# Mixture-of-experts MLP: fp32 weight loads on the sync queue with on-chip casts, TensorE transposes of x, and a reworked load and compute schedule

A Trainium2 kernel in Tile, reviewed for correctness before it was run.

## The reference

~~~python
import numpy as np
def setup_inputs():
    n_experts, capacity, hidden, expert_hidden = 8, 256, 512, 2048
    return {
        "x": np.random.randn(n_experts, capacity, hidden).astype(np.float32),
        "w1": np.random.randn(n_experts, hidden, expert_hidden).astype(np.float32),
        "w2": np.random.randn(n_experts, expert_hidden, hidden).astype(np.float32),
        "b1": np.random.randn(n_experts, expert_hidden).astype(np.float32),
        "b2": np.random.randn(n_experts, hidden).astype(np.float32),
    }
def reference(x: np.ndarray, w1: np.ndarray, w2: np.ndarray,
              b1: np.ndarray, b2: np.ndarray) -> np.ndarray:
    h = np.matmul(x, w1) + b1[:, np.newaxis, :]
    h = np.maximum(h, 0)
    return (np.matmul(h, w2) + b2[:, np.newaxis, :]).astype(np.float32)
import numpy as _np_drawn
_drawn = setup_inputs
def setup_inputs():
    _np_drawn.random.seed(5911908)
    return _drawn()
~~~

## The kernel before

This version passed the check below.

~~~python
from contextlib import ExitStack
import concourse.bass as bass
import concourse.tile as tile
from concourse import bass_utils, mybir
from concourse._compat import with_exitstack
@with_exitstack
def kernel_body(
    ctx: ExitStack,
    tc: tile.TileContext,
    x: bass.AP,
    w1: bass.AP,
    w2: bass.AP,
    b1: bass.AP,
    b2: bass.AP,
    out: bass.AP,
):
    nc = tc.nc
    fp32 = mybir.dt.float32
    fp16 = mybir.dt.float16
    E, T, H = x.shape
    M = w1.shape[2]
    P = 128
    nTB = T // P
    nKC = H // P
    nJ = M // P
    B = 32
    nB = P // B
    LAG = 3
    REUSED = {E - 2: 2, E - 1: 3}
    LATE = range(E - 2)
    PARTS = {E - 2: ((0, 25, False), (25, 121, True), (121, 128, False))}
    nXF32 = 2
    X_LOADS = {2: 2, 4: 4}
    def ordered(ins):
        return tc.keep_in_program_order(ins)
    singles = ctx.enter_context(tc.tile_pool(name="singles", bufs=1))
    w1_pool = ctx.enter_context(tc.tile_pool(name="w1", bufs=3))
    w2_pool = ctx.enter_context(tc.tile_pool(name="w2", bufs=3))
    w2t_pool = ctx.enter_context(tc.tile_pool(name="w2t", bufs=1))
    x_pool = ctx.enter_context(tc.tile_pool(name="xp", bufs=1))
    xT_pool = ctx.enter_context(tc.tile_pool(name="xTp", bufs=2))
    hT_pool = ctx.enter_context(tc.tile_pool(name="hT", bufs=LAG + 1))
    out_pool = ctx.enter_context(tc.tile_pool(name="outp", bufs=E - 2))
    psum_h = ctx.enter_context(tc.tile_pool(name="psum_h", bufs=3, space=bass.MemoryType.PSUM))
    psum_o = ctx.enter_context(tc.tile_pool(name="psum_o", bufs=2, space=bass.MemoryType.PSUM))
    ones1 = singles.tile([1, P], fp16)
    b2_sb = singles.tile([1, E * H], fp16)
    b1_rows = singles.tile([E * nB, M // nB], fp32)
    b1T = singles.tile([P, nJ * B + nB - 1], fp32)
    x16 = [None] * E
    xT = [None] * E
    w1_sb = [None] * E
    w2_sb = [None] * E
    hT = [None] * E
    results = []
    pending = {}
    def load_x(first, n):
        R = n * T // P
        t = x_pool.tile([P, R, H], fp16, tag=f"x{first}", name=f"x{first}")
        ordered(nc.gpsimd.dma_start(
            out=t, in_=x[first : first + n].rearrange("e (p r) h -> (e p) r h", r=R)
        ))
        for i in range(n):
            x16[first + i] = (t, i * (P // n), R)
    def load_w1(e):
        w1_sb[e] = w1_pool.tile([P, nKC, M], fp16, tag="w1", name="w1sb")
        ordered(nc.gpsimd.dma_start(
            out=w1_sb[e], in_=w1[e].rearrange("(p kc) m -> p kc m", kc=nKC)
        ))
    def load_w2(e):
        src = w2[e].rearrange("(p j) h -> p j h", j=nJ)
        w2_sb[e] = []
        t = w2_pool.tile([P, nJ, H], fp16, tag="w2", name="w2sb")
        ordered(nc.gpsimd.dma_start(out=t, in_=src))
        w2_sb[e].append((0, nJ, t))
    def load_w2_piece(e, lo, hi):
        t = w2t_pool.tile([P, hi - lo, H], fp16, tag=f"w2_{lo}", name=f"w2_{lo}")
        src = w2[e].rearrange("(p j) h -> p j h", j=nJ)
        ordered(nc.gpsimd.dma_start(out=t, in_=src[:, lo:hi, :]))
        if w2_sb[e] is None:
            w2_sb[e] = []
        w2_sb[e].append((lo, hi, t))
    def transposes(e):
        t, p0, R = x16[e]
        n = R // nTB
        xT[e] = xT_pool.tile([P, nKC, T], fp16, tag="xT", name="xT")
        for g in range(T // R // B):
            src = t[p0 + B * g : p0 + B * (g + 1)]
            for b in range(nB):
                block = src[:, :, b * (H // nB) : (b + 1) * (H // nB)].rearrange(
                    "p (n tb) (i kc) -> p tb kc n i", tb=nTB, kc=nKC)
                out = xT[e][b * B : (b + 1) * B].rearrange(
                    "p kc (tb g i n) -> p tb g kc n i", tb=nTB, i=B, n=n)
                if n == 1:
                    nc.vector.transpose(out=out[:, :, g, :, 0, :], in_=block[:, :, :, 0, :])
                    continue
                for tb in range(nTB):
                    nc.vector.transpose(out=out[:, tb, g], in_=block[:, tb])
    def first_product(e):
        hT[e] = hT_pool.tile([P, nJ, T], fp16, tag="hT", name="hT")
        for j in range(nJ):
            bias_at = j * B + e * nB + nB - 1
            ph = psum_h.tile([P, T], fp32, tag="ph", name="ph")
            for kc in range(nKC):
                ordered(nc.tensor.matmul(
                    out=ph,
                    lhsT=w1_sb[e][:, kc, :].rearrange("p (q j) -> p q j", j=nJ)[:, :, j],
                    rhs=xT[e][:, kc, :],
                    start=(kc == 0),
                    stop=(kc == nKC - 1),
                ))
            nc.scalar.activation(
                out=hT[e][:, j, :],
                in_=ph,
                func=mybir.ActivationFunctionType.Relu,
                bias=b1T[:, bias_at : bias_at + 1],
                scale=1.0,
            )
            if j == nJ // 2 and e + 1 < E:
                transposes(e + 1)
    def flush(e):
        dst, src = pending.pop(e)
        ordered(nc.gpsimd.dma_start(out=dst, in_=src))
    def store(e, po):
        if e in REUSED:
            out_sb = results[REUSED[e]]
        else:
            results.append(out_pool.tile([P, nTB, H], fp32, tag="out", name="out"))
            out_sb = results[e]
        nc.vector.tensor_copy(out=out_sb[:, 0, :], in_=po[0])
        nc.scalar.copy(out=out_sb[:, 1, :], in_=po[1])
        dst = out[e].rearrange("(p tb) h -> p tb h", tb=nTB)
        if e in LATE:
            pending[e] = (dst, out_sb)
            return
        for p0, p1, scalar in PARTS.get(e, ((0, P, False),)):
            (nc.scalar if scalar else nc.sync).dma_start(out=dst[p0:p1], in_=out_sb[p0:p1])
    def second_product(e):
        po = []
        for tb in range(nTB):
            t = psum_o.tile([P, H], fp32, tag=f"po{tb}", name=f"po{tb}")
            po.append(t)
            ordered(nc.tensor.matmul(
                out=t, lhsT=ones1, rhs=b2_sb[0:1, e * H : (e + 1) * H], start=True, stop=False,
            ))
        for lo, hi, t in w2_sb[e]:
            for tb in range(nTB):
                for j in range(lo, hi):
                    ordered(nc.tensor.matmul(
                        out=po[tb],
                        lhsT=hT[e][:, j, tb * P : (tb + 1) * P],
                        rhs=t[:, j - lo, :],
                        start=False,
                        stop=(j == nJ - 1),
                    ))
        store(e, po)
    x32 = []
    for e in range(nXF32):
        x32.append(out_pool.tile([P, nTB, H], fp32, tag="out", name="x32"))
        nc.sync.dma_start(out=x32[e], in_=x[e].rearrange("(p tb) h -> p tb h", tb=nTB))
    load_w1(0)
    ordered(nc.gpsimd.dma_start(
        out=b2_sb,
        in_=b2.rearrange("e h -> (e h)").rearrange("(o f) -> o f", o=1),
    ))
    ordered(nc.gpsimd.dma_start(out=b1_rows, in_=b1.rearrange("e (b i) -> (e b) i", b=nB)))
    nc.vector.memset(ones1, 1.0)
    for e in range(nXF32):
        t = x_pool.tile([P, nTB, H], fp16, tag=f"x{e}", name=f"x{e}")
        nc.vector.tensor_copy(out=t, in_=x32[e])
        x16[e] = (t, 0, nTB)
        if e == 0:
            transposes(e)
    for b in range(nB):
        nc.vector.transpose(
            out=b1T[b * B : (b + 1) * B, nB - 1 - b : nB - 1 - b + nJ * B],
            in_=b1_rows.rearrange("r (i j) -> r j i", j=nJ),
        )
    ring = []
    for s in range(1, E + LAG - 1):
        if s < E:
            if s in X_LOADS:
                ring.append((s - 2, load_x, (s, X_LOADS[s])))
            ring.append((s - 2, load_w1, (s,)))
        if s >= LAG:
            ring.append((s - 2, load_w2, (s - LAG,)))
    for lo, hi in ((0, 8), (8, 12), (12, 16)):
        ring.append((0, load_w2_piece, (E - 1, lo, hi)))
    for e in LATE:
        ring.append((e + LAG + 1, flush, (e,)))
    for s in range(E + LAG):
        while ring and ring[0][0] <= s:
            _, put, args = ring.pop(0)
            put(*args)
        if s < E:
            first_product(s)
        if s >= LAG:
            second_product(s - LAG)
    assert not ring and not pending
_INS = ['x', 'w1', 'w2', 'b1', 'b2']
_OUTS = [((8, 256, 512), 'float32')]
def kernel(**inputs):
    import numpy as _np
    import concourse.bacc as _bacc
    import concourse.tile as _tile
    from concourse import mybir as _mybir
    from concourse.bass_utils import run_bass_kernel_spmd as _run
    nc = _bacc.Bacc("TRN2", target_bir_lowering=False, num_devices=1)
    arrays, args = {}, []
    for name in _INS:
        a = _np.ascontiguousarray(inputs[name])
        if a.dtype.kind in "iu":
            a = a.astype(_np.int64)
        arrays[f"in_{name}_dram"] = a
        args.append(nc.dram_tensor(f"in_{name}_dram", a.shape, _mybir.dt.from_np(a.dtype), kind="ExternalInput").ap())
    for i, (shape, dtype) in enumerate(_OUTS):
        dt = _mybir.dt.from_np(_np.dtype(dtype))
        args.append(nc.dram_tensor(f"out_{i}_dram", shape, dt, kind="ExternalOutput").ap())
    with _tile.TileContext(nc) as tc:
        kernel_body(tc, *args)
    r = _run(nc, [arrays], core_ids=[0])
    got = tuple(r.results[0][f"out_{i}_dram"] for i in range(len(_OUTS)))
    return got[0]
~~~

## The change

The rewrite moves the weight and activation loads from casting DMAs on the GpSimd queue to plain fp32 DMAs on the sync queue, which land in a two-slot staging pool, with VectorE casting them to fp16. The x blocks are transposed on TensorE through an identity into one PSUM bank instead of by 32x32 VectorE transposes. A single `loads` list drives both the prefetch, two entries ahead, and the compute order, so that each expert's second product follows the next expert's first. Almost every instruction is kept in program order, and the results stay in SBUF until all stores are issued at the end.

~~~diff
--- before.py
+++ after.py
@@ -2,8 +2,9 @@
 import concourse.bass as bass
 import concourse.tile as tile
 from concourse import bass_utils, mybir
 from concourse._compat import with_exitstack
+from concourse.masks import make_identity
 @with_exitstack
 def kernel_body(
     ctx: ExitStack,
     tc: tile.TileContext,
@@ -24,180 +25,168 @@
     nKC = H // P
     nJ = M // P
     B = 32
     nB = P // B
-    LAG = 3
-    REUSED = {E - 2: 2, E - 1: 3}
-    LATE = range(E - 2)
-    PARTS = {E - 2: ((0, 25, False), (25, 121, True), (121, 128, False))}
-    nXF32 = 2
-    X_LOADS = {2: 2, 4: 4}
-    def ordered(ins):
+    nX0 = 2
+    CAST = 2048
+    def o(ins):
         return tc.keep_in_program_order(ins)
     singles = ctx.enter_context(tc.tile_pool(name="singles", bufs=1))
-    w1_pool = ctx.enter_context(tc.tile_pool(name="w1", bufs=3))
-    w2_pool = ctx.enter_context(tc.tile_pool(name="w2", bufs=3))
-    w2t_pool = ctx.enter_context(tc.tile_pool(name="w2t", bufs=1))
-    x_pool = ctx.enter_context(tc.tile_pool(name="xp", bufs=1))
+    raw_pool = ctx.enter_context(tc.tile_pool(name="raw", bufs=2))
+    w_pool = ctx.enter_context(tc.tile_pool(name="w", bufs=3))
     xT_pool = ctx.enter_context(tc.tile_pool(name="xTp", bufs=2))
-    hT_pool = ctx.enter_context(tc.tile_pool(name="hT", bufs=LAG + 1))
-    out_pool = ctx.enter_context(tc.tile_pool(name="outp", bufs=E - 2))
+    hT_pool = ctx.enter_context(tc.tile_pool(name="hT", bufs=2))
+    out_pool = ctx.enter_context(tc.tile_pool(name="outp", bufs=E))
     psum_h = ctx.enter_context(tc.tile_pool(name="psum_h", bufs=3, space=bass.MemoryType.PSUM))
     psum_o = ctx.enter_context(tc.tile_pool(name="psum_o", bufs=2, space=bass.MemoryType.PSUM))
+    psum_x = ctx.enter_context(tc.tile_pool(name="psum_x", bufs=1, space=bass.MemoryType.PSUM))
     ones1 = singles.tile([1, P], fp16)
+    ident = singles.tile([P, P], fp16)
     b2_sb = singles.tile([1, E * H], fp16)
     b1_rows = singles.tile([E * nB, M // nB], fp32)
     b1T = singles.tile([P, nJ * B + nB - 1], fp32)
-    x16 = [None] * E
-    xT = [None] * E
-    w1_sb = [None] * E
-    w2_sb = [None] * E
-    hT = [None] * E
-    results = []
-    pending = {}
-    def load_x(first, n):
-        R = n * T // P
-        t = x_pool.tile([P, R, H], fp16, tag=f"x{first}", name=f"x{first}")
-        ordered(nc.gpsimd.dma_start(
-            out=t, in_=x[first : first + n].rearrange("e (p r) h -> (e p) r h", r=R)
-        ))
-        for i in range(n):
-            x16[first + i] = (t, i * (P // n), R)
-    def load_w1(e):
-        w1_sb[e] = w1_pool.tile([P, nKC, M], fp16, tag="w1", name="w1sb")
-        ordered(nc.gpsimd.dma_start(
-            out=w1_sb[e], in_=w1[e].rearrange("(p kc) m -> p kc m", kc=nKC)
-        ))
-    def load_w2(e):
-        src = w2[e].rearrange("(p j) h -> p j h", j=nJ)
-        w2_sb[e] = []
-        t = w2_pool.tile([P, nJ, H], fp16, tag="w2", name="w2sb")
-        ordered(nc.gpsimd.dma_start(out=t, in_=src))
-        w2_sb[e].append((0, nJ, t))
-    def load_w2_piece(e, lo, hi):
-        t = w2t_pool.tile([P, hi - lo, H], fp16, tag=f"w2_{lo}", name=f"w2_{lo}")
-        src = w2[e].rearrange("(p j) h -> p j h", j=nJ)
-        ordered(nc.gpsimd.dma_start(out=t, in_=src[:, lo:hi, :]))
-        if w2_sb[e] is None:
-            w2_sb[e] = []
-        w2_sb[e].append((lo, hi, t))
+    x0_sb = singles.tile([P, nX0, nTB, H], fp16)
+    x_sb = singles.tile([P, E - nX0, nTB, H], fp16)
+    raw = {}
+    w_sb = {}
+    xT = {}
+    hT = {}
+    results = {}
+    def x_of(e):
+        return x0_sb[:, e] if e < nX0 else x_sb[:, e - nX0]
+    def load(key, pieces=None):
+        kind, e = key
+        if kind == "w1":
+            raw[key] = raw_pool.tile([P, nKC, M], fp32, tag="raw", name="raw1")
+            src = w1[e].rearrange("(p kc) m -> p kc m", kc=nKC)
+        elif kind == "w2":
+            raw[key] = raw_pool.tile([P, nJ, H], fp32, tag="raw", name="raw2")
+            src = w2[e].rearrange("(p j) h -> p j h", j=nJ)
+        else:
+            raw[key] = raw_pool.tile([P, E - nX0, nTB, H], fp32, tag="raw", name="rawx")
+            src = x[nX0:].rearrange("e (p tb) h -> p e tb h", tb=nTB)
+        for lo, hi in pieces or ((0, src.shape[1]),):
+            o(nc.sync.dma_start(out=raw[key][:, lo:hi], in_=src[:, lo:hi]))
+    def cast(key, parts):
+        kind, e = key
+        t = raw.pop(key)
+        if kind == "x":
+            dst = x_sb
+        else:
+            dst = w_sb[key] = w_pool.tile(list(t.shape), fp16, tag="w", name=kind + "sb")
+        for lo, hi in parts:
+            o(nc.vector.tensor_copy(out=dst[:, lo:hi], in_=t[:, lo:hi]))
     def transposes(e):
-        t, p0, R = x16[e]
-        n = R // nTB
+        src = x_of(e)
+        pt = psum_x.tile([P, nKC, T], fp16, tag="px", name="px")
+        for kc in range(nKC):
+            for tb in range(nTB):
+                o(nc.tensor.transpose(
+                    out=pt[:, kc, tb * P : (tb + 1) * P],
+                    in_=src[:, tb].rearrange("p (i kc) -> p kc i", kc=nKC)[:, kc],
+                    identity=ident,
+                ))
         xT[e] = xT_pool.tile([P, nKC, T], fp16, tag="xT", name="xT")
-        for g in range(T // R // B):
-            src = t[p0 + B * g : p0 + B * (g + 1)]
-            for b in range(nB):
-                block = src[:, :, b * (H // nB) : (b + 1) * (H // nB)].rearrange(
-                    "p (n tb) (i kc) -> p tb kc n i", tb=nTB, kc=nKC)
-                out = xT[e][b * B : (b + 1) * B].rearrange(
-                    "p kc (tb g i n) -> p tb g kc n i", tb=nTB, i=B, n=n)
-                if n == 1:
-                    nc.vector.transpose(out=out[:, :, g, :, 0, :], in_=block[:, :, :, 0, :])
-                    continue
-                for tb in range(nTB):
-                    nc.vector.transpose(out=out[:, tb, g], in_=block[:, tb])
+        o(nc.vector.tensor_copy(out=xT[e], in_=pt))
     def first_product(e):
         hT[e] = hT_pool.tile([P, nJ, T], fp16, tag="hT", name="hT")
+        w = w_sb.pop(("w1", e))
         for j in range(nJ):
             bias_at = j * B + e * nB + nB - 1
             ph = psum_h.tile([P, T], fp32, tag="ph", name="ph")
             for kc in range(nKC):
-                ordered(nc.tensor.matmul(
+                o(nc.tensor.matmul(
                     out=ph,
-                    lhsT=w1_sb[e][:, kc, :].rearrange("p (q j) -> p q j", j=nJ)[:, :, j],
+                    lhsT=w[:, kc, :].rearrange("p (q j) -> p q j", j=nJ)[:, :, j],
                     rhs=xT[e][:, kc, :],
                     start=(kc == 0),
                     stop=(kc == nKC - 1),
                 ))
-            nc.scalar.activation(
+            o(nc.scalar.activation(
                 out=hT[e][:, j, :],
                 in_=ph,
                 func=mybir.ActivationFunctionType.Relu,
                 bias=b1T[:, bias_at : bias_at + 1],
                 scale=1.0,
-            )
-            if j == nJ // 2 and e + 1 < E:
-                transposes(e + 1)
-    def flush(e):
-        dst, src = pending.pop(e)
-        ordered(nc.gpsimd.dma_start(out=dst, in_=src))
-    def store(e, po):
-        if e in REUSED:
-            out_sb = results[REUSED[e]]
-        else:
-            results.append(out_pool.tile([P, nTB, H], fp32, tag="out", name="out"))
-            out_sb = results[e]
-        nc.vector.tensor_copy(out=out_sb[:, 0, :], in_=po[0])
-        nc.scalar.copy(out=out_sb[:, 1, :], in_=po[1])
-        dst = out[e].rearrange("(p tb) h -> p tb h", tb=nTB)
-        if e in LATE:
-            pending[e] = (dst, out_sb)
-            return
-        for p0, p1, scalar in PARTS.get(e, ((0, P, False),)):
-            (nc.scalar if scalar else nc.sync).dma_start(out=dst[p0:p1], in_=out_sb[p0:p1])
+            ))
     def second_product(e):
         po = []
         for tb in range(nTB):
             t = psum_o.tile([P, H], fp32, tag=f"po{tb}", name=f"po{tb}")
             po.append(t)
-            ordered(nc.tensor.matmul(
+            o(nc.tensor.matmul(
                 out=t, lhsT=ones1, rhs=b2_sb[0:1, e * H : (e + 1) * H], start=True, stop=False,
             ))
-        for lo, hi, t in w2_sb[e]:
+        w = w_sb.pop(("w2", e))
+        step = 4
+        for lo in range(0, nJ, step):
             for tb in range(nTB):
-                for j in range(lo, hi):
-                    ordered(nc.tensor.matmul(
+                for j in range(lo, lo + step):
+                    o(nc.tensor.matmul(
                         out=po[tb],
                         lhsT=hT[e][:, j, tb * P : (tb + 1) * P],
-                        rhs=t[:, j - lo, :],
+                        rhs=w[:, j, :],
                         start=False,
                         stop=(j == nJ - 1),
                     ))
-        store(e, po)
+        results[e] = out_pool.tile([P, nTB, H], fp32, tag="out", name="out")
+        for tb in range(nTB):
+            if tb == 0 and e == E - 1:
+                o(nc.vector.tensor_copy(out=results[e][:, tb, :], in_=po[tb]))
+            else:
+                o(nc.scalar.copy(out=results[e][:, tb, :], in_=po[tb]))
+    def store(e):
+        o(nc.sync.dma_start(
+            out=out[e].rearrange("(p tb) h -> p tb h", tb=nTB), in_=results[e]
+        ))
+    quarters = tuple((a, a + 4) for a in range(0, nJ, 4))
+    kcs = tuple((a, a + 1) for a in range(nKC))
+    LAST = ("w2", E - 1)
+    PIECES = {LAST: ((0, 8), (8, 12), (12, 16)), ("w2", E - 2): ((0, 8), (8, 16))}
+    loads = []
+    for s in range(E):
+        if s == nX0:
+            loads.append(("x", 0))
+        loads.append(("w1", s))
+        if s >= 1:
+            loads.append(("w2", s - 1))
+    loads.append(LAST)
     x32 = []
-    for e in range(nXF32):
+    for e in range(nX0):
         x32.append(out_pool.tile([P, nTB, H], fp32, tag="out", name="x32"))
-        nc.sync.dma_start(out=x32[e], in_=x[e].rearrange("(p tb) h -> p tb h", tb=nTB))
-    load_w1(0)
-    ordered(nc.gpsimd.dma_start(
+        o(nc.sync.dma_start(out=x32[e], in_=x[e].rearrange("(p tb) h -> p tb h", tb=nTB)))
+    o(nc.gpsimd.dma_start(out=b1_rows, in_=b1.rearrange("e (b i) -> (e b) i", b=nB)))
+    o(nc.gpsimd.dma_start(
         out=b2_sb,
         in_=b2.rearrange("e h -> (e h)").rearrange("(o f) -> o f", o=1),
     ))
-    ordered(nc.gpsimd.dma_start(out=b1_rows, in_=b1.rearrange("e (b i) -> (e b) i", b=nB)))
     nc.vector.memset(ones1, 1.0)
-    for e in range(nXF32):
-        t = x_pool.tile([P, nTB, H], fp16, tag=f"x{e}", name=f"x{e}")
-        nc.vector.tensor_copy(out=t, in_=x32[e])
-        x16[e] = (t, 0, nTB)
+    make_identity(nc, ident)
+    for e in range(nX0):
+        o(nc.vector.tensor_copy(out=x0_sb[:, e], in_=x32[e]))
         if e == 0:
-            transposes(e)
+            transposes(0)
     for b in range(nB):
-        nc.vector.transpose(
+        o(nc.vector.transpose(
             out=b1T[b * B : (b + 1) * B, nB - 1 - b : nB - 1 - b + nJ * B],
             in_=b1_rows.rearrange("r (i j) -> r j i", j=nJ),
-        )
-    ring = []
-    for s in range(1, E + LAG - 1):
-        if s < E:
-            if s in X_LOADS:
-                ring.append((s - 2, load_x, (s, X_LOADS[s])))
-            ring.append((s - 2, load_w1, (s,)))
-        if s >= LAG:
-            ring.append((s - 2, load_w2, (s - LAG,)))
-    for lo, hi in ((0, 8), (8, 12), (12, 16)):
-        ring.append((0, load_w2_piece, (E - 1, lo, hi)))
-    for e in LATE:
-        ring.append((e + LAG + 1, flush, (e,)))
-    for s in range(E + LAG):
-        while ring and ring[0][0] <= s:
-            _, put, args = ring.pop(0)
-            put(*args)
-        if s < E:
-            first_product(s)
-        if s >= LAG:
-            second_product(s - LAG)
-    assert not ring and not pending
+        ))
+    AHEAD = 2
+    for key in loads[:AHEAD]:
+        load(key, PIECES.get(key))
+    for n, key in enumerate(loads):
+        kind, e = key
+        cast(key, {"w1": kcs, "w2": quarters}.get(kind) or tuple((i, i + 2) for i in range(0, E - nX0, 2)))
+        if n + AHEAD < len(loads):
+            load(loads[n + AHEAD], PIECES.get(loads[n + AHEAD]))
+        if kind == "w1":
+            first_product(e)
+            if e + 1 < E:
+                transposes(e + 1)
+        elif kind == "w2":
+            second_product(e)
+    for e in range(E):
+        store(e)
 _INS = ['x', 'w1', 'w2', 'b1', 'b2']
 _OUTS = [((8, 256, 512), 'float32')]
 def kernel(**inputs):
     import numpy as _np
~~~

## The check

The check is the build for the chip, then a run in the instruction-level simulator with its race detector on. The run must end, and the outputs must be finite and agree with the reference within bounds. The ways it can end:

A. it passes
B. a data race: two accesses to the same memory (SBUF, PSUM or DRAM) that nothing orders, a PSUM bank conflict among them
C. a semaphore race: a wait that different increments can meet, or an increment or clear that is not ordered with a wait and can change what the wait sees
D. deadlock or hang: instructions wait on each other for ever, whether the build finds the cycle, the simulator stops, or the run times out
E. NaN or inf turns up in an output or on the way
F. wrong values: finite, but they differ from the reference by more than the check allows
G. a read of memory that was never written or still holds another tile's data, or an access out of bounds
H. the build refuses the kernel: no space, an operand or instruction that the hardware rules do not allow, or a check of the builder such as low-precision accumulation
I. the chip stops the program with an error

## The review, before the run

**Least trusted place: when `x_sb` is written and when it is first read.** Experts 0 and 1 use `x0_sb`, which is filled before the main loop. Experts 2 to 7 use `x_sb`, through `return x0_sb[:, e] if e < nX0 else x_sb[:, e - nX0]`. The only writer of `x_sb` is `cast(("x", 0), ...)`.

The list begins w1_0, w1_1, w2_0, x, w1_2, w2_1, because `if s == nX0: loads.append(("x", 0))` fires at s = 2. The main loop then runs as follows.

- n=0 (w1_0): cast, load w2_0, `first_product(0)`, `transposes(1)`. This reads `x0_sb[:, 1]`, which is written.
- n=1 (w1_1): cast, load x into raw, `first_product(1)`, then `transposes(e + 1)` with e = 1, which is `transposes(2)`. This reads `x_sb[:, 0]`.
- n=2 (w2_0): cast, load w1_2, `second_product(0)`.
- n=3 (x): the cast makes the first write to `x_sb`.

The eight TensorE transposes for expert 2 therefore read `x_sb` two trips before its first write. At n=1 only the DMA into the fp32 staging tile has been issued.

Reordering cannot rescue this. Dependencies follow trace order, so the later cast becomes a write after that read. The VectorE chain is also held in order: `o(nc.vector.tensor_copy(out=xT[e], in_=pt))` for expert 2 precedes the x cast. No earlier tile uses this single-buffer slot, so the bytes are simply never written.

It could be reported as a read of unwritten memory, or as NaN flowing through `xT[2]` into `hT[2]` and the output. Because a tile gets its slot at its first write, a build stop over the unplaced tile is also possible. Experts 3 to 7 are transposed from n=4 onward, after the cast, and are sound.

**Slots, checked and safe**
- `raw`, 2 slots: load n+2 follows cast n, which is the last reader of that slot.
- `w`, 3 slots: w1_2 takes w1_0's slot after `first_product(0)`; w2_1 takes w1_1's; w1_3 takes w2_0's after `second_product(0)`. The pattern repeats.
- `hT`, 2 slots: `hT[2]` at n=4 follows `second_product(0)` at n=2; `hT[3]` at n=6 follows `second_product(1)` at n=5.
- `xT`, 2 slots: `xT[e+1]` replaces `xT[e-1]`, whose first product is done.
- `outp`, 8 slots, 10 tiles: the two x32 tiles are released by the early casts. Eight results can then be held until the stores, so there is no slot cycle.

**Space.** Per partition: raw 64 KiB, w 48, xT 4, hT 16, out 32, singles about 29. That is about 193 KiB, against about 208 usable. PSUM needs 3 + 4 + 1 = 8 banks.

**PSUM.** `pt` is [128, 4, 256] fp16, exactly 2 KiB. Each transpose writes an even run of 128 starting on a 4-byte boundary, which the Trainium skill's PSUM page gives as the form that lands correctly. No accumulation group shares that bank. The `po` groups start with the bias matmul, and each has its own bank.

**Layouts**
- `pt[i, kc, tb*128+p]` holds x[token 2p+tb, feature 4i+kc], which matches w1's `(p kc)` and the output's `(p tb)`.
- Hidden unit 16q+j matches w2's `(p j)`.
- `bias_at` ranges from 3 to 511, inside the columns that every quadrant of `b1T` writes.
- The w2 pieces cover 0 to 16 exactly, and the x cast parts cover 0 to 6.

**Dtypes and numerics.** Transpose input, identity and output are all fp16. Sync DMAs do not cast; the only casting DMA is b2's, on GpSimd. Precision matches the earlier version.

**Ordering.** Tile derives the semaphores and here keeps two engines' same-bank accesses apart. There is no manual synchronisation.

Chances: A 0.02, B 0.01, C 0.01, D 0.11, E 0.22, F 0.03, G 0.52, H 0.07, I 0.01.

Forecast: G

## The result

The version produced NaN or inf.

~~~text
NonfiniteError: px_340 has 131072 nan elements, 100%
~~~

## The repair

A later version passed the same check. Against the failing version:

~~~diff
--- before.py
+++ after.py
@@ -144,9 +144,9 @@
     PIECES = {LAST: ((0, 8), (8, 12), (12, 16)), ("w2", E - 2): ((0, 8), (8, 16))}
     loads = []
     for s in range(E):
-        if s == nX0:
+        loads.append(("w1", s))
+        if s == nX0 - 1:
             loads.append(("x", 0))
-        loads.append(("w1", s))
         if s >= 1:
             loads.append(("w2", s - 1))
     loads.append(LAST)
@@ -180,8 +180,10 @@
             load(loads[n + AHEAD], PIECES.get(loads[n + AHEAD]))
         if kind == "w1":
             first_product(e)
-            if e + 1 < E:
+            if e + 1 < E and e + 1 != nX0:
                 transposes(e + 1)
+        elif kind == "x":
+            transposes(nX0)
         elif kind == "w2":
             second_product(e)
     for e in range(E):
~~~

## Which parts matter

Each of these was run through the same check:

- only the part of the repair at lines 147 to 149 (from `if s == nX0:`) of the failing version: produced NaN or inf, as before
- only the part of the repair at lines 183 to 185 (from `if e + 1 < E:`) of the failing version: passed the check

## Why

**The fault.** `x_sb`, which holds the fp16 x of experts 2 to 7, is read for expert 2 before the code writes any of it. Three places combine to cause this:

- `if s == nX0: loads.append(("x", 0))` puts the x entry fourth. The list begins w1_0, w1_1, w2_0, x, w1_2.
- `if e + 1 < E: transposes(e + 1)` under `kind == "w1"` transposes the next expert without asking whether its x has been cast.
- `x_of` sends every expert from `nX0` = 2 upward to `x_sb`, whose only writer is `cast(("x", 0), ...)`.

The loop then runs as follows:

- n=0 (w1_0) calls `transposes(1)`, which reads `x0_sb[:, 1]`, already written.
- n=1 (w1_1) calls `first_product(1)` and then `transposes(2)`, which reads `x_sb[:, 0]`. At this point x has only had its DMA into the fp32 staging tile issued.
- n=2 (w2_0) does not touch x.
- n=3 (x) makes the first write to `x_sb`, two trips too late.

Tile takes dependencies from the order of the code, so it treats the cast as a write that follows the read. Nothing makes the transposes wait for the cast.

**From there to the message.** The simulator fills memory that was never written with NaN. Expert 2's block `x_sb[:, 0]` has 128 × 2 × 512 = 131072 elements. The eight 128 × 128 transposes turn it into `pt`, which is 128 × 4 × 256 = 131072 elements. The tool reports `px_340 has 131072 nan elements, 100%`, so a whole transposed block is NaN. The `px` tag belongs to `pt`, so the check stopped there, ahead of any output.

**The repair.** The second part cures the fault. The guard `e + 1 != nX0` removes the early call for expert 2. The branch `elif kind == "x": transposes(nX0)` makes that call in the trip of the x cast, after the cast. The read now follows the write in code order, so Tile orders the transposes behind the cast. Run alone, this part passed. With the failing version's list it places `transposes(2)` at n=3, still ahead of `first_product(2)` at n=4. It silences no check: expert 2 now gets its real data.

The first part moves the x entry directly after w1_1, ahead of w2_0. Run alone it gave NaN or inf as before: the cast moves up to n=2, but `transposes(2)` still runs at the end of n=1. It is not needed for the cure. In the full repair it moves the x load ahead of the load of w2_0, and the x cast and the transposes of expert 2 ahead of `second_product(0)`.

The pass with the second part alone also clears the rest of the rewrite under this check, including the staging pool, the identity, the fp16 PSUM tile and the store order.

**Not settled.** The message does not name the expert; the trace and the runs of parts do. No run shows how the builder placed `x_sb`, given that its first use is a read; it is only known that execution was reached.

## On a chip

Yes, by the code: the transposes for expert 2 would read whatever bytes lie in `x_sb`, and nothing orders the later cast ahead of them, so expert 2's output would be computed from those bytes and not from its x: wrong unless they happened to match, and possibly finite and without an error. Experts 3 to 7 are transposed after the cast and would be unaffected. This rests on the code alone; what SBUF would hold there is not shown, and the failing version was not run on a chip.

## The review in hindsight

The review named the cause exactly but chose G instead of E. The deciding step was writing out the list and finding "The main loop then runs as follows", with `transposes(2)` at n=1 and the x cast at n=3. Its argument that reordering cannot help was also right.

The letter was lost at "It could be reported as a read of unwritten memory, or as NaN flowing through `xT[2]`". The review left that choice open and gave G 0.52 against E 0.22. The wording of G does cover such a read. The simulator refuses most reads of bytes that still belong to an earlier tile. Here the transposes' read of bytes never written went through, and the NaN in them was found in what the transposes produced, `px`. `x_sb` is allocated once from the `bufs=1` pool `singles` and never reused, so its bytes held no earlier tile's data.

For the NaN case the review named `xT[2]` onward; the check met it one step earlier, in `px`.

## What to carry to other kernels

When one list drives loads, casts and compute, write out its first entries and mark for each buffer the trip of its first write and of its first read, above all where an index crosses from one buffer to another, as at `nX0`. A next-item call such as `transposes(e + 1)` needs its producer earlier in code order; here an issued DMA into a staging tile did not count, and moving the producer forward by one entry did not cure it. A TensorE transpose's read ahead of the first write of its input tile turned up in this check as NaN in what the transpose produced.
